# A change to a kernel

A Trainium2 kernel in raw Bass. Each change is traced through the code before it is run; then its result is given, and at the end why.

## The inputs

From the reference program:

~~~python
D_MODEL = 1024
BATCH = 1
SEQ = 512
DEPTH = 2
GRID_W = 64
CTX_LEN = 256
HEAD_DIM = 64
ROPE_THETA = 10000.0
EPS = 1e-6
Q_BLOCK = 128
A_Q_HEADS = 8
A_KV_HEADS = 2
A_WIDTH = A_Q_HEADS * HEAD_DIM
A_KV_WIDTH = A_KV_HEADS * HEAD_DIM
B_WIDTH = D_MODEL // 2
B_WINDOWS = (2, 4, 8, 16)
B_GROUPS = len(B_WINDOWS)
B_GROUP_W = B_WIDTH // B_GROUPS
EVEN_IN = A_WIDTH + 2 * A_KV_WIDTH + B_WIDTH
EVEN_MIX = A_WIDTH + B_WIDTH
C_Q_HEADS = 16
C_KV_HEADS = 4
C_WIDTH = C_Q_HEADS * HEAD_DIM
C_KV_WIDTH = C_KV_HEADS * HEAD_DIM
ODD_IN = C_WIDTH + 2 * C_KV_WIDTH
WINDOW = 128
N_SIDE = WINDOW // Q_BLOCK
BAND_BLOCKS = 2 * N_SIDE + 1
BAND_LEN = BAND_BLOCKS * Q_BLOCK
FFN_HIDDEN = int(math.ceil(8 * D_MODEL / 3 / 256)) * 256
N_EVEN = (DEPTH + 1) // 2
N_ODD = DEPTH // 2
NORM_EPS = 1e-6
A_HEADS = 8
A_NOPE = 64
A_ROPE = 32
A_KV_RANK = 128
A_V_DIM = 64
A_SCALE = (A_NOPE + A_ROPE) ** -0.5
IDX_HEADS = 8
IDX_DIM = 64
TOPK_MAX = 256
B_HEADS = 4
B_QK_DIM = 64
C_HEADS = 16
def setup_inputs(seed=0):
    out = dict(first_inputs(seed))
    for name, value in second_inputs(seed + 1).items():
        if name != "x":
            out[name + "_2"] = value
    return out
def setup_inputs(seed=0):
    import zlib
    import numpy as np
    out = dict(_drawn_inputs(seed))
    spreads = {}
    factors = {'g_pre_mix': 2.685,
     'we_q_gain': 8.0,
     'we_k_gain': 8.0,
     'wo_sink': 64.0,
     'norm_mix_2': 6.447,
     'norm_ffn_2': 6.014,
     'norm_final_2': 8.096,
     'ev_kv_gain_2': 8.0,
     'ev_lambda_2': 7.579,
     'ev_subln_2': 8.0,
     'od_cmp_pe_2': 4.639}
    for name, (base, spread) in spreads.items():
        noise = np.random.default_rng([zlib.crc32(name.encode()), seed]).standard_normal(out[name].shape)
        drawn = base * np.exp(spread * noise) if base else spread * noise
        out[name] = __import__('jax').numpy.asarray(drawn.astype(out[name].dtype))
    for name, factor in factors.items():
        out[name] = (out[name] * factor).astype(out[name].dtype)
    return out
~~~

## The kernel

This version passes the check below. Parts that the changes do not touch are left out, as marked.

~~~python
import math
from contextlib import ExitStack, contextmanager
import numpy as np
import concourse.bass as bass
from concourse import mybir
F32 = mybir.dt.float32
F32R = mybir.dt.float32r
BF16 = mybir.dt.bfloat16
ALU = mybir.AluOpType
ACT = mybir.ActivationFunctionType
AX = mybir.AxisListType
P = 128
D = 1024
DC = D // P
SEQ = 512
CTX = 256
TOK = SEQ + CTX
QT = SEQ // P
HD = 64
# ... lines 20 to 35 left out
class Chain:
    def __init__(self, eng, sem):
        self.eng, self.sem, self.n, self.i, self.per, self.base = eng, sem, 0, None, 0, 0
# ... lines 39 to 44 left out
    def link(self, ins):
        self.eng.wait_ge(self.sem, self.mark(ins))
# ... lines 47 to 59 left out
    def __init__(self, nc, ctx):
        self.nc, self.ctx, self.total = nc, ctx, {}
        self.sems = {}
        self.counted = []
        self.slab_count = 0
        self.side_in = 0
        self.base0 = -(-nc.sbuf_base // 64) * 64
        self.stages = []
        self.row_uses = {}
# ... lines 69 to 86 left out
    def at(self, name, shape, dt, offset):
        return self.nc.alloc_sbuf_tensor_at(name, shape, dt, offset=self.base0 + offset)
# ... lines 89 to 91 left out
    def __init__(self, kit):
        self.kit = kit
        self.prev = self.next = None
        kit.stages.append(self)
# ... lines 96 to 106 left out
    def __init__(self, kit):
        super().__init__(kit)
        kit.reserve("w_lo_ready", 2)
        kit.reserve("idx_relu", 4)
        kit.reserve("idx_acc", 2)
        kit.reserve("slab_mm", 2)
        kit.reserve("psum_free0", 1)
        kit.reserve("psum_free1", 1)
        kit.reserve("o_free", 2)
# ... lines 116 to 121 left out
    def __init__(self, kit, cols, shift, groups, hi, lo):
        self.kit, self.cols, self.shift, self.groups, self.hi, self.lo = kit, cols, shift, groups, hi, lo
        self.T = groups[-1][1]
        self.b = {n: kit.reserve(n, c) for n, c in (("pre_hi", DC), ("pre_lo", DC), ("mean_ready", 1), ("r_ready", 1))}
# ... lines 126 to 138 left out
        at = slice(c, c + 1) if isinstance(c, int) else bass.ds(c, 1)
# ... lines 140 to 144 left out
        at = slice(c, c + 1) if isinstance(c, int) else bass.ds(c, 1)
# ... lines 146 to 153 left out
class Modulation(Stage):
    TILES = 16
    def __init__(self, kit, w, cols_in, x_in, consts_in, rest_in, masks):
        super().__init__(kit)
        self.w, self.cols_in, self.x_in, self.consts_in, self.rest_in, self.masks = w, cols_in, x_in, consts_in, rest_in, masks
        for name in ("cols_in", "x_in", "consts_in", "rest_in", "silu_0", "silu_c", "mod_mm", "mod_row", "mod_turn", "mod_done", "x_sq", "x_acc"):
            kit.sem(name)
        for c in range(DC):
            kit.sem(f"mod_in{c}")
        self.pre = Pre(kit, kit.scale_mix[:, 0], kit.shift_mix[:, 0], X_CTX, kit.h_hi, kit.h_lo)
# ... lines 164 to 167 left out
        for dst, src in self.cols_in:
            sp.dma_start(dst, src).then_inc(k.sems["cols_in"], 16)
        chunk(0)
        for dst, src in self.x_in:
# ... lines 172 to 174 left out
        for dst, src in self.consts_in:
# ... lines 176 to 178 left out
        for dst, src in self.rest_in:
# ... lines 180 to 185 left out
    def scalar(self, act, chain):
# ... lines 187 to 201 left out
        act.activation(k.mod_sb[:], k.ps[:, 7, :], ACT.Copy).then_inc(k.sems["mod_row"], 1)
# ... lines 203 to 208 left out
    def tensor(self, pe):
        k = self.kit
        pe.wait_ge(k.sems["silu_c"], 1)
        for c in range(DC):
# ... lines 213 to 216 left out
            if c == 5:
                pe.wait_ge(k.sems["x_acc"], DC - 1)
                means(pe, k, 4, k.n_acc, TOK).then_inc(k.sems["mean_ready"], 1)
# ... lines 220 to 224 left out
    def vector(self, dve, chain):
        k = self.kit
        for c in range(1, DC):
# ... lines 228 to 230 left out
            dve.tensor_tensor(k.n_acc[:], k.n_acc[:], k.x_sq[:, c % 2], ALU.add).then_inc(k.sems["x_acc"], 1)
        dve.wait_ge(k.sems["consts_in"], 16 * len(self.consts_in))
        dve.wait_ge(k.sems["mod_turn"], 1)
        tiles = lambda t: t[:, 0:self.TILES, :].rearrange("p (j b) m -> p j b m", b=4)
# ... lines 235 to 242 left out
def modulated(k, dve, l, name, groups):
    part = ("shift_mix", "scale_mix", "gate_mix", "shift_ffn", "scale_ffn", "gate_ffn").index(name)
    gain = (None, 0, 1, None, 2, 3)[part]
    dst = (k.shift_mix, k.scale_mix, k.gate_mix, k.shift_ffn, k.scale_ffn, k.gate_ffn)[part]
# ... lines 247 to 255 left out
class ModRows:
    def __init__(self, kit, w, first, count, per, groups, parts, gated=False):
        self.kit, self.w, self.first, self.per, self.groups, self.parts = kit, w, first, per, groups, parts
        self.turns, self.ops = count // per, per * len(groups)
        self.double = not gated
        self.b_done = kit.reserve("mrow_done", self.turns)
        self.b_op = kit.reserve("mrow_op", self.turns * self.ops)
        self.uses = {}
        for s in range(2 if self.double else 1):
            for q in range(per):
                self.uses[s, q] = kit.row_uses.get((s, q), 0)
                kit.row_uses[s, q] = self.uses[s, q] + (self.turns // 2 if self.double else self.turns)
                kit.sem(f"mrow_in{s}{q}")
# ... lines 269 to 288 left out
    def finish(self, dve, chain):
        k = self.kit
        at = slice(self.first, self.first + self.turns * self.per)
# ... lines 292 to 311 left out
    chain.link(act.activation(out, mean, ACT.Ln, bias=k.eps[:, 0:1]))
    return act.activation(out, out, ACT.Exp, scale=-0.5)
class Gate(Stage):
    def __init__(self, kit, groups, cols, norm_cols, shift, hi, lo):
        super().__init__(kit)
        self.groups, self.cols, self.T = groups, cols, groups[-1][1]
        kit.stages[-2].feed()
        self.b = {n: kit.reserve(n, c) for n, c in (("y_mean", 1), ("y_rstd", 1), ("gate_t", DC), ("gate_x", DC), ("sq_ready", DC), ("sq_used", DC - 1))}
        self.pre = Pre(kit, norm_cols, shift, groups, hi, lo)
# ... lines 321 to 326 left out
        means(pe, k, 4, k.n_sq[:, c % 2], self.T, c == 0, c == DC - 1).then_inc(k.sems["sq_used"] if c < DC - 1 else k.sems["mean_ready"], 1)
    def scalar(self, act, chain):
# ... lines 329 to 338 stand in the diff
            self.pre.act_hi(act, c)
            if c >= 2:
# ... lines 341 to 343 left out
    def vector(self, dve, chain):
# ... lines 345 to 347 left out
        for c in range(DC):
# ... lines 349 to 354 left out
            dve.tensor_tensor(k.x[:, c, :T], k.x[:, c, :T], k.n_t[:, c % 2, :T], ALU.add).then_inc(k.sems["gate_x"], 1)
# ... lines 356 to 361 left out
    def __init__(self, kit, src, cols, dst):
        super().__init__(kit)
        self.src, self.cols, self.dst, self.T = src, cols, dst, SEQ
        kit.stages[-2].feed()
        self.b = {n: kit.reserve(n, 1) for n in ("y_mean", "y_rstd")}
# ... lines 367 to 380 left out
class Linear(Stage):
    def __init__(self, kit, w, hi, lo, groups, mode, dst=None, segs=None, side=None, rows=None, norm=None, post=None):
        super().__init__(kit)
        self.rows, self.norm, self.post = rows, norm, post
        self.side, self.feeds = side, False
        self.w, self.hi, self.lo, self.mode, self.dst = w, hi, lo, mode, dst
        self.tokens = groups
        self.M, self.KT, self.T = w.shape[0], w.shape[2] // P, groups[-1][1]
        self.shifted = norm is not None and norm.shift is not None
        self.halves = self.shifted and self.T == SEQ
        self.groups = [(0, SEQ // 2), (SEQ // 2, SEQ + 2)] if self.halves else [(0, SEQ), (SEQ, TOK + 2)] if self.shifted else groups
        self.segs = segs or [(0, self.M, 1.0)]
        M = self.M
        self.n0 = kit.slab_count
        kit.slab_count += M
        self.b_hi = kit.reserve("w_hi_ready", M)
        self.b_lo = kit.reserve("w_lo_ready", M)
        self.b_mm = kit.reserve("slab_mm", M)
        for e in range(2):
            kit.reserve(f"psum_free{e}", (M + 1) // 2 if self.slot(0) == e else M // 2)
            kit.sem(f"raw_in{e}")
        self.b_silu = kit.reserve("silu_ready", M // 2 if mode == "gated" else 0)
        self.b_act = kit.reserve("act_ready", M // 2 if mode == "gated" else 0)
        self.b_su = kit.reserve("silu_used", M // 2 if mode == "gated" else 0)
        self.b_gate = kit.reserve("gate_in", M // 2 if mode == "gated" else 0)
        self.b_ev = kit.reserve("evicted", 2 * M if self.shifted and mode == "copy" else 0)
        if post:
            self.feed()
# ... lines 409 to 418 left out
    def square(self, act, m, e):
        k, T = self.kit, self.T
        act.activation(k.f_sq[:, e % 2, :T].unsqueeze(1), self.tile(m), ACT.Square, scale=D ** -0.5).then_inc(k.sems["sq_ready"], 1)
    def tile(self, m):
        return self.dst[:, bass.ds(m, 1) if not isinstance(m, int) else slice(m, m + 1), :self.T]
    def slot(self, e):
# ... lines 425 to 439 left out
    def sync(self, sp):
        k = self.kit
        def load(m, i, e):
            s = self.slot(e)
            sp.wait_ge(k.sems["w_lo_ready"], m + (self.b_lo - 1))
            sp.dma_start(k.w_raw[:, s, 0:self.KT * P], (self.w[bass.ds(m, 1)] if not isinstance(m, int) else self.w[m:m + 1]).rearrange("o p n -> p (o n)")).then_inc(k.sems[f"raw_in{s}"], 16)
        self.slabs(sp, load)
    def high(self, act, m, i, e):
        k, s = self.kit, self.slot(e)
        act.wait_ge(k.sems[f"raw_in{s}"], self.turn(i, e) * 16 + 16)
        act.wait_ge(k.sems["slab_mm"], m + (self.b_mm - 1))
        act.activation(k.w_hi[:, s, 0:self.KT * P], k.w_raw[:, s, 0:self.KT * P], ACT.Copy).then_inc(k.sems["w_hi_ready"], 1)
# ... lines 452 to 454 left out
    def empty(self, eng, scale, m, e):
        k, s, T = self.kit, self.slot(e), self.T
        eng.wait_ge(k.sems["slab_mm"], m + (self.b_mm + 1))
        dst, src = self.tile(m), self.main(s).unsqueeze(1)
        if self.norm:
            r = k.n_r[:, :T].unsqueeze(1)
            if self.shifted:
                eng.tensor_scalar(k.b_col[:, e % 2, :], self.shift_sums(s), scale, None, ALU.mult).then_inc(k.sems["evicted"], 1)
# ... lines 463 to 487 left out
        eng.tensor_tensor(k.n_acc[:, :T], k.n_acc[:, :T], k.f_sq[:, e % 2, :T], ALU.add).then_inc(k.sems["sq_used"], 1)
# ... lines 489 to 557 left out
    def two(self, pe, order):
        k, left, begun, low = self.kit, [sum(1 for x in order if isinstance(x, tuple) and x[0] == e) for e in range(2)], set(), set()
        for step in order:
# ... lines 561 to 563 left out
            e, part, c = step
# ... lines 565 to 578 left out
    def tensor(self, pe):
# ... lines 580 to 631 left out
        if a and a.mode == "gated":
            made = lambda n: (lambda: pe.wait_ge(k.sems["act_ready"], a.b_act + n))
# ... lines 634 to 640 left out
    def vector(self, dve, chain):
# ... lines 642 to 644 left out
        if self.mode == "gated":
# ... lines 646 to 648 left out
            with chain.loop(self.M // 2, 4 + (2 if self.shifted else 0)) as p:
# ... lines 650 to 672 left out
                dve.tensor_tensor(k.act_lo[:, at, :T], k.f_t[:, :T].unsqueeze(1), k.act_hi[:, at, :T].bitcast(F32), ALU.subtract).then_inc(k.sems["act_ready"], 1)
# ... lines 674 to 691 left out
class Rope(Stage):
    def __init__(self, kit, t, m0, m1, rot, table, hi=None, lo=None, lo0=0, T=SEQ):
        super().__init__(kit)
        self.t, self.m0, self.n, self.rot, self.table = t, m0, m1 - m0, rot, table
        self.hi, self.lo, self.lo0, self.T = hi, lo, lo0, T
        self.b_mm = kit.reserve("rot_mm", self.n)
        self.b_c = kit.reserve("rot_cos", self.n)
        self.b_a = kit.reserve("rot_sum", self.n)
        self.b_h = kit.reserve("rot_hi", self.n if lo is not None else 0)
        self.b_d = kit.reserve("rot_done", self.n if lo is not None else 0)
    def turns(self, eng, body, chain=None, per=0):
# ... lines 703 to 709 left out
    def at(self, m, first=None):
        first = self.m0 if first is None else first
        return bass.ds(m + first, 1) if not isinstance(m, int) else slice(first + m, first + m + 1)
# ... lines 713 to 721 left out
    def gpsimd(self, pool, chain):
        k = self.kit
        def body(m, e):
            self.before(pool, "rot_sum", self.b_a, m, 2)
            pool.tensor_tensor(k.rot_c[:, e % 2, :].unsqueeze(1), self.t[:, self.at(m), 0:SEQ], self.table[:, 0, :].unsqueeze(1), ALU.mult).then_inc(k.sems["rot_cos"], 1)
        self.turns(pool, body)
    def scalar(self, act, chain):
# ... lines 729 to 731 left out
        def body(m, e):
# ... lines 733 to 736 left out
            act.activation(self.hi[:, self.at(m), 0:T], k.rot_q[:, e % 2, 0:T].unsqueeze(1), ACT.Copy).then_inc(k.sems["rot_hi"], 1)
        self.turns(act, body, chain if T > SEQ else None, 1)
    def vector(self, dve, chain):
# ... lines 740 to 744 left out
        def body(m, e):
# ... lines 746 to 749 left out
            if self.lo is None:
                dve.tensor_tensor(self.t[:, self.at(m), 0:SEQ], k.rot_s[:].unsqueeze(1), k.rot_c[:, e % 2, :].unsqueeze(1), ALU.add).then_inc(k.sems["rot_sum"], 1)
            else:
                self.before(dve, "rot_done", self.b_d, m, 2)
                dve.tensor_tensor(k.rot_q[:, e % 2, 0:SEQ], k.rot_s[:], k.rot_c[:, e % 2, :], ALU.add).then_inc(k.sems["rot_sum"], 1)
# ... lines 755 to 771 left out
class Transposes(Stage):
    def __init__(self, kit, batches):
        super().__init__(kit)
        self.batches = batches
        self.b_t = kit.reserve("tp_ready", len(batches))
        self.b_f = kit.reserve("tp_free", len(batches))
        self.b_h = kit.reserve("tp_hi", sum(1 for b in batches if b[3]))
# ... lines 779 to 782 left out
        for n, (blocks, parts, _, _) in enumerate(self.batches):
# ... lines 784 to 789 left out
    def scalar(self, act, chain):
        k, h = self.kit, 0
        for n, (_, parts, _, high) in enumerate(self.batches):
            if high:
                act.wait_ge(k.sems["tp_ready"], self.b_t + n + 1)
                high(act, k.ps[0:parts, self.bank(n), :]).then_inc(k.sems["tp_hi"], 1)
    def vector(self, dve, chain):
        k, h = self.kit, 0
        for n, (_, parts, out, high) in enumerate(self.batches):
            if high:
                h += 1
                dve.wait_ge(k.sems["tp_hi"], self.b_h + h)
            else:
# ... lines 803 to 809 stand in the diff
        self.slots_qk, self.by_qk, self.by_max = (2, 2, 2) if self.wide else (4, 3, 2)
        self.queries = queries
# ... lines 812 to 818 stand in the diff
        self.ca = [int(tr) for *_, tr in self.units]
        self.cb = [int(tr and len(tiles(qi)) > 1) for _, qi, _, _, tr in self.units]
        n = J * self.U
# ... lines 822 to 828 stand in the diff
                with eng.Fori(0, self.J - 1) as j:
                    body(j, False)
            else:
                with chain.loop(self.J - 1, per) as j:
# ... lines 833 to 837 left out
    def steps(self, eng, unit, batch, chain=None, per=0):
        U, Z = self.U, self.Z
# ... lines 840 to 855 left out
    def g(self, j, u, name, plus=0):
        return j * self.U + (u + self.b[name] + plus)
# ... lines 858 to 860 left out
    def gb(self, j, n, name, plus=0):
        return j * self.B + (n + self.b[name] + plus)
    def sc(self, u, n):
        s = u % self.slots_qk
# ... lines 865 to 872 stand in the diff
                for a in range(2):
                    half = 64 * (a ^ part)
# ... lines 875 to 886 stand in the diff
        def qk(j, u):
            a, qi, n, i, tr = self.units[u]
            if self.queries and (u == 0 or self.units[u - 1][2] != n):
                pe.wait_ge(S["q_staged"], j * (4 * self.B) + (self.b_q + 4 * n + 4))
            self.scores(pe, self.sc(u, 1024 if self.wide else 512), j, a, qi).then_inc(S["scores_ready"], 1)
        def turn_round(j, u):
# ... lines 893 to 895 left out
            pe.wait_ge(S["prepared"], self.g(j, u, "prepared", 1))
# ... lines 897 to 911 left out
        def output(j, n, i):
            if i == self.Z:
                return
            if i == 0:
                pe.wait_ge(S["pt_a"], self.gt(j, self.Z * (n + 1), "pt_a"))
                pe.wait_ge(S["pt_b"], self.gt(j, self.Z * (n + 1), "pt_b"))
                pe.wait_ge(S["o_free"], self.gb(j, n, "o_free", -1))
            products = self.pv(pe, k.ps[:, 6 + n % 2, :], j, n)
            part = lambda i: len(products) * i // self.Z // 2 * 2 if i < self.Z else len(products)
            for product in products[part(i):part(i + 1)]:
                ins = product()
            if i == self.Z - 1:
                ins.then_inc(S["pv_ready"], 1)
# ... lines 925 to 927 left out
    def vector(self, dve, chain):
        k, S = self.kit, self.kit.sems
# ... lines 930 to 938 left out
        def prepare(j, u):
# ... lines 940 to 942 left out
            if self.sink:
                chain.link(dve.tensor_tensor(k.den[:, u % 2, 0:1], den, k.sink_exp[:, u % 2, 0:1], ALU.add))
                den = k.den[:, u % 2, 0:1]
# ... lines 946 to 954 stand in the diff
            if there(self.by_max):
                neg_max(j + (u + self.by_max) // self.U, (u + self.by_max) % self.U)
            if there(1):
                prepare(j + (u + 1) // self.U, (u + 1) % self.U)
            if tr:
                s0 = self.slots(n, qi)
                dve.wait_ge(S["tr_a"], self.gt(j, u, "tr_a", 1))
# ... lines 962 to 969 stand in the diff
        prepare(0, 0)
        pm, fm = self.marks
        per = self.U * ((2 if self.sink else 0)) + sum((1 + pm(u)) if self.prepare is not None else 0 for u in range(self.U)) + fm * self.B
# ... lines 973 to 975 left out
    def scalar(self, act, chain):
        k, S = self.kit, self.kit.sems
# ... lines 978 to 986 left out
        def unit(j, u, there):
# ... lines 988 to 990 left out
            if tr and nt > na:
                s0 = self.slots(n, qi)
                act.wait_ge(S["tr_b"], self.gt(j, u, "tr_b", 1))
                act.activation(self.turned(n, a, s0 + na, s0 + nt, i), k.ps[:, 5, 0:(nt - na) * P].rearrange("p (t c) -> p t c", c=P), ACT.Copy).then_inc(S["pt_b"], 1)
            elif tr:
                act.wait_ge(S["tr_a"], self.gt(j, u, "tr_a", 1))
            else:
                act.wait_ge(S["prepared"], self.g(j, u, "prepared", 2))
# ... lines 999 to 1008 stand in the diff
class PadKeys(Stage):
    def __init__(self, kit, jobs):
        super().__init__(kit)
        self.jobs = jobs
    def scalar(self, act, chain):
        for dst, hi, lo in self.jobs:
# ... lines 1015 to 1017 left out
        for dst, hi, lo in self.jobs:
# ... lines 1019 to 1021 left out
        for dst, hi, lo in self.jobs:
# ... lines 1023 to 1025 left out
    def __init__(self, kit, dst, src):
        super().__init__(kit)
        self.dst, self.src = dst, src
# ... lines 1029 to 1036 left out
    def __init__(self, kit, loads, wait=True):
        super().__init__(kit)
        self.wait = wait
        self.loads = loads
        self.b = kit.side_in
        kit.side_in += 16 * len(loads)
        kit.sem("side_in")
    def scalar(self, act, chain):
        for dst, src in self.loads:
# ... lines 1046 to 1049 left out
    def __init__(self, kit, steps):
        super().__init__(kit)
        self.steps = steps
    def vector(self, dve, chain):
        self.steps(dve, chain)
class HeadNorm(Stage):
    def __init__(self, kit, tiles, n, T):
        super().__init__(kit)
        self.tiles, self.n, self.T, self.g = tiles, n, T, P // n
        self.block = kit.block2[:, 0:P:HD] if n == HD else kit.ones[:, 0:1]
        c = len(tiles)
        self.b = {s: kit.reserve(s, m) for s, m in (("hn_sq", c), ("hn_sum", c), ("hn_std", 1), ("hn_rstd", 1), ("hn_spread", c), ("hn_done", c))}
    def col(self, i, q):
        at = (i * (self.T // P) + q) * self.g
        return slice(at, at + self.g)
    def scalar(self, act, chain):
        k, S, T = self.kit, self.kit.sems, self.T
        for i, (t, _) in enumerate(self.tiles):
# ... lines 1068 to 1070 left out
        act.wait_ge(S["hn_sum"], self.b["hn_sum"] + len(self.tiles))
        n = self.col(len(self.tiles), 0).start
        act.activation(k.hn_col[:, 0:n], k.ps[:, 0, 0:n], ACT.Sqrt, bias=k.eps[:, 0:1], scale=1.0 / self.n).then_inc(S["hn_std"], 1)
    def tensor(self, pe):
        k, S, T = self.kit, self.kit.sems, self.T
# ... lines 1076 to 1081 left out
        for i in range(len(self.tiles)):
            if i >= 2:
                pe.wait_ge(S["hn_done"], self.b["hn_done"] + i - 1)
            spread_columns(pe, k, self.spread(i), k.hn_rcol[:, self.col(i, 0).start:self.col(i + 1, 0).start], self.g, T).then_inc(S["hn_spread"], 1)
    def spread(self, i):
        return flat(self.kit.ps[:, 2 + 2 * (i % 2):4 + 2 * (i % 2)])
    def vector(self, dve, chain):
        k, S, T = self.kit, self.kit.sems, self.T
# ... lines 1090 to 1092 left out
        for i, (t, gain) in enumerate(self.tiles):
            dve.wait_ge(S["hn_spread"], self.b["hn_spread"] + i + 1)
            dve.scalar_tensor_tensor(t, t, gain, self.spread(i)[:, :T], ALU.mult, ALU.mult).then_inc(S["hn_done"], 1)
class Products(Stage):
    def __init__(self, kit, jobs):
        super().__init__(kit)
        self.jobs = jobs
        self.b_m = kit.reserve("job_mm", len(jobs))
        self.b_f = kit.reserve("job_free", len(jobs))
        self.b_h = kit.reserve("job_hi", sum(1 for j in jobs if j[2]))
    def tensor(self, pe):
        k, S = self.kit, self.kit.sems
        for n, (mms, out, high) in enumerate(self.jobs):
# ... lines 1106 to 1110 left out
    def scalar(self, act, chain):
        k, S = self.kit, self.kit.sems
        for n, (_, out, high) in enumerate(self.jobs):
            if high:
                act.wait_ge(S["job_mm"], self.b_m + n + 1)
                high(act, k.ps[:, 2 * (n % 2):2 * (n % 2) + 2]).then_inc(S["job_hi"], 1)
    def vector(self, dve, chain):
        k, S, h = self.kit, self.kit.sems, 0
        for n, (_, out, high) in enumerate(self.jobs):
# ... lines 1120 to 1150 left out
class Indexer(Stage):
    def __init__(self, kit, iq0, ik):
        super().__init__(kit)
        self.iq0, self.ik = iq0, ik
        self.J, self.U = 4, 8
        n = self.J * self.U
        self.b = {s: kit.reserve(s, c) for s, c in (("iq_staged", self.J), ("scores_ready", n), ("idx_relu", n), ("idx_acc", n))}
# ... lines 1158 to 1181 left out
    def vector(self, dve, chain):
        k, b = self.kit, self.b
        chain.link(dve.memset(k.iscore[:], 0.0))
        with dve.Fori(0, self.J) as j:
            for u in range(self.U):
# ... lines 1187 to 1191 left out
                dve.scalar_tensor_tensor(k.iscore[:, qi, 0:n], k.rel[:, u % 2, 0:n], k.iw[:, qi, at], k.iscore[:, qi, 0:n], ALU.mult, ALU.add).then_inc(k.sems["idx_acc"], 1)
# ... lines 1193 to 1195 left out
        for qi in range(1, QT):
# ... lines 1197 to 1215 left out
        for qi in range(1, QT):
# ... lines 1217 to 1219 left out
class CmpAttend(Stage):
    def __init__(self, kit, q0):
        super().__init__(kit)
        self.q0 = q0
        self.b = {s: kit.reserve(s, 8) for s in ("cs_mm", "cs_sub", "cs_exp", "cs_p", "cs_tr", "cs_pa", "cs_pb", "cs_pv", "cs_out")}
# ... lines 1225 to 1227 left out
        k, b, S = self.kit, self.b, self.kit.sems
# ... lines 1229 to 1262 left out
    def vector(self, dve, chain):
        k, b, S = self.kit, self.b, self.kit.sems
        bc = lambda ap: ap.unsqueeze(2).to_broadcast([P, 8, 32])
        v3 = lambda ap: ap.rearrange("p (u n) -> p u n", n=32)
        def shift(n):
# ... lines 1268 to 1270 left out
            dve.tensor_tensor(v3(k.c_s[:, n % 2]), s, bc(k.c_m[:]), ALU.add).then_inc(S["cs_sub"], 1)
            dve.wait_ge(S["cs_sub"], b["cs_sub"] + n + 1)
        def normalise(n):
# ... lines 1274 to 1279 left out
            dve.tensor_tensor(v3(k.c_p[:, n % 2]), v3(k.c_e[:, n % 2]), bc(k.c_r[:, 16:24]), ALU.mult).then_inc(S["cs_p"], 1)
# ... lines 1281 to 1291 left out
        k, b, S = self.kit, self.b, self.kit.sems
        dve.wait_ge(S["cs_pv"], b["cs_pv"] + n + 1)
        dve.tensor_copy(k.o_t[:, n, :], k.ps[:, 6 + n % 2, :]).then_inc(S["cs_out"], 1)
    def scalar(self, act, chain):
        k, b, S = self.kit, self.b, self.kit.sems
# ... lines 1297 to 1302 left out
        for n in range(8):
# ... lines 1304 to 1306 left out
            act.activation(k.c_pt[0:32, 2 * (n % 2) + 1, :], k.ps[0:32, 5, :], ACT.Copy).then_inc(S["cs_pb"], 1)
class Doubled(Stage):
    def __init__(self, kit, src, dst):
        super().__init__(kit)
        self.src, self.dst = src, dst
        kit.dma_count("doubled", 4)
# ... lines 1313 to 1318 left out
class Split(Stage):
    def __init__(self, kit, tiles, in_place=False, chunks=()):
        super().__init__(kit)
        self.chunks = list(chunks)
        self.tiles, self.in_place = tiles, in_place
        self.b = kit.reserve("split_hi", len(tiles))
        self.b_lo = kit.reserve("split_lo", len(tiles))
    def scalar(self, act, chain):
        k, S = self.kit, self.kit.sems
        for n, (src, hi, lo) in enumerate(self.tiles):
# ... lines 1329 to 1335 left out
            act.activation(hi, src, ACT.Copy).then_inc(S["split_hi"], 1)
# ... lines 1337 to 1340 left out
        k, S = self.kit, self.kit.sems
# ... lines 1342 to 1345 left out
    def __init__(self, kit, out, src):
        super().__init__(kit)
        self.out, self.src = out, src
        kit.sem("stored")
# ... lines 1350 to 1353 left out
    def __init__(self, kit, act_part):
        super().__init__(kit)
        self.act_part = act_part
    def scalar(self, act, chain):
        self.act_part(act, chain)
def memory(kit):
    H, A, Y, TMP, W, C = 24576, 73856, 123008, 147584, 159872, 184448
    k, at = kit, kit.at
# ... lines 1362 to 1384 left out
    k.qkv2, k.qkv2_hi = at("qkv2", [P, 26, SEQ], F32, A), at("qkv2_hi", [P, 26, SEQ], F32R, A)
    k.probs = at("probs", [P, 2, TOK], F32, H)
    k.pt6 = at("pt6", [P, 2, 2, 6, 256], F32, H + 6144)
    k.pt4 = at("pt4", [P, 2, 2, 4, 256], F32, H + 6144)
# ... lines 1389 to 1396 stand in the diff
    k.split_t = at("split_t", [P, 2, SEQ], F32, H + 8192)
    k.hn_sq = at("hn_sq", [P, 2, TOK], F32, H)
    k.lo_0 = at("lo_0", [P, 5, TOK], F32R, A + 30720)
    k.mean = at("mean", [P, 4, TOK], F32, A + 46080)
# ... lines 1401 to 1403 left out
    k.v_tok0 = at("v_tok0", [P, 6, P], F32, A + 79232)
    k.lo_1 = at("lo_1", [P, 8, SEQ], F32R, A + 36864)
    k.lo_k1 = at("lo_k1", [P, 2, TOK], F32R, A + 53248)
    k.o_t1 = at("o_t1", [P, 8, SEQ], F32, A + 59392)
    k.v_tok = at("v_tok", [P, 6, 256], F32, A + 75776)
# ... lines 1409 to 1419 left out
    k.lo_3 = at("lo_3", [P, 12, SEQ], F32R, A + 43008)
# ... lines 1421 to 1434 left out
    k.ident, k.ones, k.rot_a, k.rot_b, k.block2 = (small(n, [P, P]) for n in ("ident", "ones", "rot_a", "rot_b", "block2"))
# ... lines 1436 to 1453 left out
    k.sink, k.neg_sink = small("sink", [P, 16]), small("neg_sink", [P, 16])
# ... lines 1455 to 1460 left out
    k.rinv = small("rinv", [P, 16])
# ... lines 1462 to 1478 left out
def split_out(k, h, chunk, cols, scale=None):
    T, (h_hi, h_lo) = cols, h
    s = scale if scale is not None else 1.0
    def high(act, psum):
        return act.activation(h_hi[:, chunk, T[0]:T[1]], psum, ACT.Copy, scale=s)
# ... lines 1484 to 1489 left out
def plan(k, d):
    ds = lambda j, at=0, n=1: slice(at + j, at + j + n) if isinstance(j, int) else bass.ds(j + at, n)
# ... lines 1492 to 1502 left out
    def rows(first, count, per, groups, parts, gated=False):
        return ModRows(k, d["w_mod_rows"], first, count, per, groups, parts, gated)
    def ffn(l, groups, h, norm, beside={}, post=None):
        for c, (c0, c1) in enumerate(FFN_CHUNKS):
# ... lines 1507 to 1514 left out
    def queries(hi, lo, tile, lo_tile, col0=0, width=256):
        def of(j, n):
            c = slice(col0 + width * n, col0 + width * n + width)
            return hi[:, ds(j, tile), c], lo[:, ds(j, lo_tile), c]
        return of
    def stacked_scores(pe, s, a, q0, keys, regions, masks=()):
        for c, t0, width in regions:
            for part in range(2):
                ins = pe.matmul(s[:, c:c + width], k.qs[:, a, q0:q0 + P], keys[:, part, t0:t0 + width], start=(part == 0), stop=(part == 1 and not masks), skip_group_check=True)
# ... lines 1524 to 1544 stand in the diff
    in_ha = lambda c: (k.ha[0][:, c, :], k.ha[1][:, c, :])
    no_marks = (lambda u: 0, 0)
    def v_batches(src, dst, tiles, col):
        made = []
# ... lines 1549 to 1558 left out
    Rope(k, k.qkv, 0, 5, k.rot_a[:], k.table[:, 0], k.qkv_hi, k.lo_0, 0, TOK)
    Transposes(k, v_batches(lambda t: k.qkv[:, 5, t * P:(t + 1) * P], k.v_tok0, list(range(6)), 0))
    PadKeys(k, [(k.keys[0], k.qkv_hi[:, 4, :], k.lo_0[:, 4, :])])
    o0 = k.qkv[:, 6:10, :]
# ... lines 1563 to 1576 stand in the diff
            for i, (t0, t1) in enumerate(X_CTX):
                yield pe.matmul(ps[:, i, 0:t1 - t0], k.w_pool[:, g, :], k.mean[:, g, t0:t1], start=True, stop=True)
        high, low = split_out(k, (k.h_hi, k.h_lo), 4 + g, (0, TOK), k.pool_scale[:, g:g + 1])
        return (mms, lambda dve, chain, ps: low(dve, flat(ps)[:, 0:TOK]), lambda act, ps: high(act, flat(ps)[:, 0:TOK]))
# ... lines 1581 to 1596 left out
    window_terms = lambda n: ([(0, 4, 0, 256), (1, 5, 0, 256), (2, 0, 0, 256), (3, 1, 0, 256), (4, 2, P, 256)] if n == 0 else
                              [(1, 2, 0, 256), (2, 3, 0, 256), (3, 4, 0, 256), (4, 5, 0, 256), (0, 1, 0, P)])
    PadKeys(k, [(k.keys[grp], k.qkv_hi[:, 8 + grp, :], k.lo_k1[:, grp, :]) for grp in range(2)])
    def scores_window(pe, s, j, a, qi, grp):
        tiles, regions, masks = window_tiles(qi), [], []
# ... lines 1602 to 1610 left out
        return stacked_scores(pe, s, a, qi * P, k.keys[grp][:, a], regions, masks)
    for grp in range(2):
        def sinks(j, a, grp=grp):
# ... lines 1614 to 1621 stand in the diff
    g = Gate(k, X_ONLY, k.gate_mix[:, 1], k.scale_ffn[:, 1], k.shift_ffn[:, 1, 0:1], k.h_hi, k.h_lo)
    ffn(1, X_ONLY, (k.h_hi, k.h_lo), g.pre)
    g = Gate(k, X_ONLY, k.gate_ffn[:, 1], k.gains2[:, 0], None, *k.ha)
    Linear(k, d["ev_in"][0:8], *k.ha, X_ONLY, "copy", k.qkv2[:, 0:8], [(0, 1, 1.0), (1, 2, A_SCALE), (2, 3, HD ** -0.5), (3, 4, 8 ** -0.5), (4, 8, 1.0)], norm=g.pre)
# ... lines 1626 to 1655 left out
    def whole_pv(v, head):
        def pv(pe, o, j, n):
# ... lines 1658 to 1715 left out
        Step(k, lambda act, chain, kind=kind: act.activation(
            k.gel[:, :, 0:CMP_N], k.ps[:, 0, 0:P].rearrange("p (g n) -> p g n", n=32)[:, :, 0:CMP_N], ACT.Gelu_apprx_tanh,
            bias=k.pe_term[:, kind:kind + 1]))
# ... lines 1719 to 1725 left out
    padded = lambda i: (k.keys4[i % 3], k.qkv2_hi[:, key_tiles[i][0], :], k.lo_3[:, key_tiles[i][1], :])
    PadKeys(k, [padded(i) for i in range(3)])
    for kind, v_tok, gate in ((0, k.vs_tok, 1), (1, k.vw_tok, 2)):
# ... lines 1729 to 1746 stand in the diff
    ffn(3, X_ONLY, k.hb, pre)
    Norm(k, k.x, k.gains2[:, 4], k.final)
    Store(k, d["out"], k.final[:])
def uv_job(k, c, w_in):
# ... lines 1751 to 1755 left out
    high, low = split_out(k, k.ha, c, (0, SEQ))
# ... lines 1757 to 1787 left out
def build(nc, d):
    with ExitStack() as ctx:
        k = Kit(nc, ctx)
        memory(k)
        k.ps = ctx.enter_context(nc.psum_tensor("ps", [P, 8, 512], F32))
        plan(k, d)
        names = ("pe", "act", "dve", "pool")
        done = {n: k.sem("met_" + n) for n in names}
# ... lines 1796 to 1798 left out
        def meet(eng, name, n):
            eng.drain().then_inc(done[name], 1)
            if name == "pe" and k.stages[n].next:
                return
            for other in names:
                if other != name:
                    eng.wait_ge(done[other], n + 1)
        @block.sync
        def _(sp):
# ... lines 1808 to 1810 left out
        def _(pe):
# ... lines 1812 to 1815 left out
        def _(act):
# ... lines 1817 to 1821 left out
        def _(dve):
# ... lines 1823 to 1827 left out
        def _(pool):
# ... lines 1829 to 1886 left out
def layout(i):
# ... lines 1888 to 1906 left out
    two = lambda v: np.concatenate([v, v])
# ... lines 1908 to 1914 left out
    at = np.cumsum([0, 512, 256, 128, 32, 512, 64, 8, 512, 512, 512])
    part = lambda n, times=1: rep(np.arange(at[n], at[n + 1]), times)
# ... lines 1917 to 1936 left out
        both = np.stack([slabs(g), slabs(u)], 1).reshape(2 * FC, P, D)
        for c, (c0, c1) in enumerate(FFN_CHUNKS):
# ... lines 1939 to 1952 left out
~~~

## The check

Each version is built for the chip and then run in the instruction-level simulator with its race detector on. The run must end, and the outputs must be finite and agree with the reference within bounds. A version can fail by a data race, a semaphore race, a deadlock, NaN or inf, wrong values, a read of memory that it has not written, or a refusal by the build. The simulator fills memory that was never written with NaN and refuses most reads of bytes that still belong to an earlier tile.

## Change 1, to the kernel above

~~~diff
--- before.py
+++ after.py
@@ -329,10 +329,10 @@
         k, T, b = self.kit, self.T, self.b
         act.activation(k.ln_eps[:], k.eps[:], ACT.Ln)
         self.next.high(act, 0, 0, 0)
+        self.next.high(act, 1, 0, 1)
         act.wait_ge(k.sems["y_mean"], b["y_mean"] + 1)
         r = flat(k.ps[:, 6:8])[:, :T]
         inverse_root(act, chain, k, r, r).then_inc(k.sems["y_rstd"], 1)
-        self.next.high(act, 1, 0, 1)
         self.pre.act_shift(act, chain)
         for c in range(DC):
             act.wait_ge(k.sems["gate_x"], b["gate_x"] + c + 1)
@@ -803,7 +803,7 @@
                 dve.wait_ge(k.sems["tp_ready"], self.b_t + n + 1)
             out(dve, k.ps[0:parts, self.bank(n), :]).then_inc(k.sems["tp_free"], 1)
 class Attend(Stage):
-    def __init__(self, kit, J, batches, scores, tiles, slots, pv, prepare, marks, finish, pt, spread=False, sink=None, unroll=False, queries=None):
+    def __init__(self, kit, J, batches, scores, tiles, slots, pv, prepare, marks, finish, pt, scaled=False, sink=None, unroll=False, queries=None):
         super().__init__(kit)
         self.pt, self.unroll = pt, unroll or J <= 2
         self.wide = max(len(tiles(unit[1])) for batch in batches for unit in batch) * P > 512
@@ -812,7 +812,7 @@
         self.b_q = kit.reserve("q_staged", 4 * J * len(batches) if queries else 0)
         self.J, self.batches, self.scores = J, batches, scores
         self.tiles, self.slots, self.pv, self.prepare, self.marks, self.finish = tiles, slots, pv, prepare, marks, finish
-        self.spread, self.sink = spread, sink
+        self.scaled, self.sink = scaled, sink
         self.units = [(a, qi, n, i, tr) for n, batch in enumerate(batches) for a, qi, i, tr in batch]
         self.U, self.B, self.Z = len(self.units), len(batches), len(batches[0])
         assert self.U % 2 == 0 and self.B % 2 == 0
@@ -822,7 +822,7 @@
         self.b = {s: kit.reserve(s, c) for s, c in (
             ("scores_ready", n), ("neg_max", n), ("probs_ready", n), ("prepared", n), ("tr_a", J * sum(self.ca)), ("tr_b", J * sum(self.cb)),
             ("pt_a", J * sum(self.ca)), ("pt_b", J * sum(self.cb)), ("pv_ready", J * self.B), ("o_free", J * self.B),
-            ("spread_ready", J * self.B * int(spread)))}
+            ("rinv_ready", n * int(scaled)))}
     def turns(self, eng, body, chain=None, per=0):
         if not self.unroll:
             if chain is None:
@@ -865,8 +865,13 @@
         return flat(self.kit.ps[:, 2 * s:2 * s + 2])[:, :n] if self.wide else self.kit.ps[:, s, :n]
     def gpsimd(self, pool, chain):
         k = self.kit
-        if not self.queries:
+        if not self.scaled:
             return
+        def normal(j, u):
+            a, qi, *_ = self.units[u]
+            p = k.probs[:, u % 2, 0:len(self.tiles(qi)) * P]
+            pool.wait_ge(k.sems["rinv_ready"], self.g(j, u, "rinv_ready", 1))
+            pool.tensor_tensor(p, p, k.rinv[:, u:u + 1].to_broadcast([P, len(self.tiles(qi)) * P]), ALU.mult).then_inc(k.sems["prepared"], 1)
         def move(j, n):
             for part, src in enumerate(self.queries(j, n)):
                 width = src.shape[-1]
@@ -875,12 +880,17 @@
                     pool.tensor_copy(k.qs[half:half + 64, a:a + 1, 256 * n:256 * n + width], src[64 * a:64 * a + 64]).then_inc(k.sems["q_staged"], 1)
         for n in range(self.B):
             move(0, n)
+        pool.wait_ge(k.sems["q_staged"], self.b_q + 4 * self.B)
         def turn(j, last):
             for n in range(self.B):
-                u = self.Z * (n + 1)
+                for u in range(self.Z * n, self.Z * (n + 1)):
+                    normal(j, u)
                 if not last:
+                    u = self.Z * (n + 1)
+                    pool.wait_ge(k.sems["prepared"], self.g(j, u, "prepared"))
                     pool.wait_ge(k.sems["scores_ready"], self.g(j, u, "scores_ready"))
                     move(j + 1, n)
+                    pool.wait_ge(k.sems["q_staged"], j * (4 * self.B) + (self.b_q + 4 * (self.B + n + 1)))
         self.turns(pool, turn)
     def tensor(self, pe):
         k, S = self.kit, self.kit.sems
@@ -946,9 +956,10 @@
             chain_ins = dve.reciprocal(k.rinv[:, u:u + 1], den)
             if self.prepare is not None:
                 chain.link(chain_ins)
-                dve.wait_ge(S["prepared"], self.g(j, u, "prepared"))
+                if not self.scaled:
+                    dve.wait_ge(S["prepared"], self.g(j, u, "prepared"))
                 chain_ins = self.prepare(dve, chain, j, u, a, qi, k.probs[:, u % 2, 0:len(self.tiles(qi)) * P], k.rinv[:, u:u + 1])
-            chain_ins.then_inc(S["prepared"], 1)
+            chain_ins.then_inc(S["rinv_ready" if self.scaled else "prepared"], 1)
         def unit(j, u, there):
             a, qi, n, i, tr = self.units[u]
             na = (len(self.tiles(qi)) + 1) // 2
@@ -962,8 +973,7 @@
                 dve.tensor_copy(self.turned(n, a, s0, s0 + na, i), k.ps[:, 4, 0:na * P].rearrange("p (t c) -> p t c", c=P)).then_inc(S["pt_a"], 1)
         def output(j, n, i):
             if i == self.Z:
-                done = "spread_ready" if self.spread else "pv_ready"
-                dve.wait_ge(S[done], self.gb(j, n, done, 1))
+                dve.wait_ge(S["pv_ready"], self.gb(j, n, "pv_ready", 1))
                 self.finish(dve, chain, k.ps[:, 6 + n % 2, :], j, n).then_inc(S["o_free"], 1)
         for u in range(self.by_max):
             neg_max(0, u)
@@ -999,10 +1009,7 @@
             if there(2):
                 exp(j + (u + 2) // self.U, (u + 2) % self.U)
         def output(j, n, i):
-            if i == self.Z - 1 and self.spread:
-                act.wait_ge(S["pv_ready"], self.gb(j, n, "pv_ready", 1))
-                act.wait_ge(S["o_free"], self.gb(j, n, "o_free"))
-                act.activation(k.spread[:], k.ps[:, 6 + n % 2, 256:512], ACT.Copy).then_inc(S["spread_ready"], 1)
+            pass
         exp(0, 0)
         exp(0, 1)
         self.steps(act, unit, output)
@@ -1389,8 +1396,6 @@
     k.qs = at("qs", [P, 2, SEQ], F32R, H + 30720)
     k.keys = [at(f"keys{n}", [P, 2, 2, TOK], F32R, o) for n, o in enumerate((H + 34816, W + 8192))]
     k.keys4 = [at(f"keys4{n}", [P, 2, 2, SEQ], F32R, o) for n, o in enumerate((H + 34816, W + 8192, W + 16384))]
-    k.spread = at("spread", [P, 256], F32, H + 47104)
-    k.part = at("part", [P, 256], F32, H + 48128)
     k.rot_c = at("rot_c", [P, 2, SEQ], F32, W + 8192)
     k.rot_s = at("rot_s", [P, SEQ], F32, W + 12288)
     k.rot_q = at("rot_q", [P, 2, TOK], F32, W + 14336)
@@ -1524,21 +1529,16 @@
         for c, mask in masks:
             ins = pe.matmul(s[:, c:c + P], k.ident_b, mask, start=False, stop=True, skip_group_check=True)
         return ins
-    def pair_pv(v, terms, pt, units):
+    def pair_pv(v, terms, pt):
         def pv(pe, o, j, n):
-            made = [lambda i=i, a=a: pe.matmul(o[64 * a:64 * a + 64, 256 + i * P:256 + (i + 1) * P],
-                                               k.rinv[:, units(n, a, i):units(n, a, i) + 1].to_broadcast([P, HD]), k.ident[:],
-                                               start=True, stop=True, skip_group_check=True)
-                    for i in range(2) for a in range(2)]
-            return made + [lambda i=i, a=a, slot=slot, t=t, c0=c0, c1=c1: pe.matmul(
+            return [lambda i=i, a=a, slot=slot, t=t, c0=c0, c1=c1: pe.matmul(
                 o[64 * a:64 * a + 64, c0:c1], v(a, t), pt[:, n % 2, a, slot, c0:c1], start=(i == 0), stop=True, skip_group_check=True)
                 for i, (slot, t, c0, c1) in enumerate(terms(n)) for a in range(2)]
         return pv
-    def times_spread(dst):
+    def put(dst):
         def finish(dve, chain, o, j, n):
-            return dve.tensor_tensor(dst(j, n), o[:, 0:256].unsqueeze(1), k.spread[:].unsqueeze(1), ALU.mult)
+            return dve.tensor_copy(dst(j, n), o[:, 0:256].unsqueeze(1))
         return finish
-    unit4 = lambda n, a, i: 4 * n + 2 * i + a
     causal_tiles = lambda qi: list(range(qi + 1))
     causal_terms = lambda n: [(t, t, P if t == 2 * n + 1 else 0, 256) for t in range(2 * n + 2)]
     in_h = lambda c, n: (k.h_hi[:, c, 0:n], k.h_lo[:, c, 0:n])
@@ -1563,14 +1563,14 @@
     Attend(k, 4, [four(0), four(1)],
            lambda pe, s, j, a, qi: stacked_scores(pe, s, a, qi * P, k.keys[0][:, a], [(0, 0, SEQ), (SEQ, SEQ, CTX)]),
            lambda qi: list(range(6)), lambda n, qi: 0,
-           pair_pv(lambda a, t: k.v_tok0[:, t, a * HD:(a + 1) * HD], lambda n: [(t, t, 0, 256) for t in range(6)], k.pt6, unit4),
-           None, no_marks, times_spread(lambda j, n: o0[:, ds(j), 256 * n:256 * n + 256]), k.pt6, spread=True,
+           pair_pv(lambda a, t: k.v_tok0[:, t, a * HD:(a + 1) * HD], lambda n: [(t, t, 0, 256) for t in range(6)], k.pt6),
+           None, no_marks, put(lambda j, n: o0[:, ds(j), 256 * n:256 * n + 256]), k.pt6, scaled=True,
            queries=queries(k.qkv_hi, k.lo_0, 0, 0))
     Attend(k, 2, [four(0), four(1)],
            lambda pe, s, j, a, qi: stacked_scores(pe, s, a, qi * P, k.keys[0][:, a], [(0, SEQ, CTX)]),
            lambda qi: [4, 5], lambda n, qi: 0,
-           pair_pv(lambda a, t: k.v_tok0[:, t, a * HD:(a + 1) * HD], lambda n: [(0, 4, 0, 256), (1, 5, 0, 256)], k.pt6, unit4),
-           None, no_marks, times_spread(lambda j, n: o0[:, 2 * j + n:2 * j + n + 1, SEQ:TOK]), k.pt6, spread=True,
+           pair_pv(lambda a, t: k.v_tok0[:, t, a * HD:(a + 1) * HD], lambda n: [(0, 4, 0, 256), (1, 5, 0, 256)], k.pt6),
+           None, no_marks, put(lambda j, n: o0[:, 2 * j + n:2 * j + n + 1, SEQ:TOK]), k.pt6, scaled=True,
            queries=lambda j, n: (k.qkv_hi[:, 2 * j + n:2 * j + n + 1, SEQ:TOK], k.lo_0[:, 2 * j + n:2 * j + n + 1, SEQ:TOK]))
     def pool_job(g):
         def mms(pe, ps):
@@ -1614,8 +1614,8 @@
             at = dsx(j, 1, 8 * grp + 4 * a, 1)
             return k.neg_sink[:, at], k.sink[:, at]
         Attend(k, 4, [four(0), four(1)], lambda pe, s, j, a, qi, grp=grp: scores_window(pe, s, j, a, qi, grp), window_tiles, lambda n, qi: int(qi == 3),
-               pair_pv(lambda a, t, grp=grp: k.v_tok[:, t, (2 * grp + a) * HD:(2 * grp + a + 1) * HD], window_terms, k.pt6, unit4),
-               None, no_marks, times_spread(lambda j, n, grp=grp: k.o_t1[:, ds(j, 4 * grp), 256 * n:256 * n + 256]), k.pt6, spread=True, sink=sinks,
+               pair_pv(lambda a, t, grp=grp: k.v_tok[:, t, (2 * grp + a) * HD:(2 * grp + a + 1) * HD], window_terms, k.pt6),
+               None, no_marks, put(lambda j, n, grp=grp: k.o_t1[:, ds(j, 4 * grp), 256 * n:256 * n + 256]), k.pt6, scaled=True, sink=sinks,
                queries=queries(k.qkv_hi, k.lo_1, 4 * grp, 4 * grp))
     Split(k, [(k.o_t1[:, m, :], *in_h(m, SEQ)) for m in range(8)], chunks=range(8))
     Linear(k, d["wo_out"], k.h_hi, k.h_lo, X_ONLY, "copy", k.y)
@@ -1729,18 +1729,17 @@
         for grp in range(2):
             def gated(dve, chain, j, u, a, qi, probs, rinv, grp=grp, gate=gate):
                 return dve.tensor_tensor(rinv, rinv, k.gates[:, qi, dsx(j, 3, (8 * grp + 4 * a) * 3 + gate, 1)], ALU.mult)
-            def add_spread(dve, chain, o, j, n, grp=grp):
+            def add_out(dve, chain, o, j, n, grp=grp):
                 dst = k.o_t[:, ds(j, 4 * grp), 256 * n:256 * n + 256]
-                chain.link(dve.tensor_tensor(k.part[:], o[:, 0:256], k.spread[:], ALU.mult))
-                return dve.tensor_tensor(dst, dst, k.part[:].unsqueeze(1), ALU.add)
+                return dve.tensor_tensor(dst, dst, o[:, 0:256].unsqueeze(1), ALU.add)
             def scores(pe, s, j, a, qi, grp=grp, keys=k.keys4[(2 * kind + grp) % 3]):
                 n = (qi + 1) * P
                 return stacked_scores(pe, s, a, qi * P, keys[:, a], [(0, 0, n)], [(n - P, k.causal)])
             if (kind, grp) == (1, 1):
                 PadKeys(k, [padded(3)])
             Attend(k, 4, [four(0), four(1)], scores, causal_tiles, lambda n, qi: 0,
-                   pair_pv(lambda a, t, grp=grp, v_tok=v_tok: v_tok[:, t, (2 * grp + a) * HD:(2 * grp + a + 1) * HD], causal_terms, k.pt4, unit4),
-                   gated, (lambda u: 0, 1), add_spread, k.pt4, spread=True, queries=queries(k.qkv2_hi, k.lo_3, 4 * grp, 4 * grp))
+                   pair_pv(lambda a, t, grp=grp, v_tok=v_tok: v_tok[:, t, (2 * grp + a) * HD:(2 * grp + a + 1) * HD], causal_terms, k.pt4),
+                   gated, (lambda u: 0, 0), add_out, k.pt4, scaled=True, queries=queries(k.qkv2_hi, k.lo_3, 4 * grp, 4 * grp))
     Split(k, [(k.o_t[:, m, :], *in_ha(m)) for m in range(8)], chunks=range(8))
     pre = Pre(k, k.gains2[:, 3], None, X_ONLY, *k.hb)
     Linear(k, d["od_out"], *k.ha, X_ONLY, "add", k.x, post=pre)
~~~

### Trace

1. The diff, in order.
 - Gate.scalar: `self.next.high(act, 1, 0, 1)` moves ahead of the `y_mean` wait (w_raw, w_hi slot of slab 1; raw_in, slab_mm, w_hi_ready).
 - Attend.__init__: `spread` becomes `scaled`; `spread_ready` (J*B) becomes `rinv_ready` (n = J*U).
 - Attend.gpsimd: new `normal` multiplies probs by rinv in place; three self-waits are added; the early return tests `scaled`.
 - Attend.vector: reciprocal or prepare now raises `rinv_ready`; one `prepared` wait is skipped; finish waits on `pv_ready`.
 - Attend.scalar: the spread copy and its waits on `pv_ready` and `o_free` go.
 - memory: `spread` and `part` go.
 - pair_pv loses four products; `put` and `add_out` replace the spread finishes; marks go from 1 to 0; the call sites follow.

2. Gate. For m = 1, `high` waits `slab_mm >= 1 + b_mm - 1 = b_mm`, which means every slab before this Linear is done. Can that circle back through ACT? `y_mean` is a mean over the fed Linear's output, so it needs that Linear's last slab evicted, hence its `slab_mm`. The new wait is therefore implied by the wait it now precedes. `raw_in` needs SP's load of m = 1, which waits `w_lo_ready >= b_lo`, all earlier low parts; the last slab's product itself uses that low part. The overwritten w_hi slot was last read by a slab counted in `slab_mm`, and by the low subtraction counted in `w_lo_ready`, which the load awaits. What `slabs` puts on SP between the two loads is left out. In the printed lines nothing in the move depends on `y_rstd`.

3. Operands of `normal`. probs is F32 SBUF `[P, len*128]`, rinv is an F32 SBUF column broadcast along the free dimension, and the output is probs. No PSUM operand is involved, so the Trainium skill's ban on GPSIMD touching PSUM is met. Each core works on its own 16 partitions. For U = 8, `k.rinv[:, u:u + 1]` stays within 16 columns. The width equals the slice DVE passes to prepare, so the access stays within the unit's tiles.

4. Read after write for probs and rinv. ACT's exp raises probs_ready, and the denominator reaches DVE's `dve.reciprocal(k.rinv[:, u:u + 1], den)`; the DVE wait line is left out, but den comes from that exp. DVE raises `rinv_ready`, and pool waits `g(j, u, "rinv_ready", 1)` = j*8 + u + b + 1. First trip: b+1. (1,3): b+12. Last (3,7): b+32 = b + n. One increment is made per unit, by one FIFO engine. With `gated`, `chain.link(chain_ins)` completes the reciprocal before rinv is multiplied in place, and the product carries the increment. Both factors are in rinv before pool reads it.

5. Downstream. Pool raises `prepared`, and PE's `pe.wait_ge(S["prepared"], self.g(j, u, "prepared", 1))` precedes the transpose, so PE turns normalised values. In a scaled Attend only pool increments `prepared`: the DVE line picks one name or the other. The total remains n per Attend, so later bases agree.

6. Could a slot be overwritten early? exp(u+2) reuses probs slot u%2. ACT first waits `tr_b` or `tr_a` of u, raised by PE after `prepared`, which followed pool's access. den slot u%2 is covered by the same chain through the reciprocal. rinv column u is rewritten at (j+1,u), after DVE's `tr_a` waits for far earlier units, which pass through pool's increment too. Both orders are transitive over semaphores.

7. Pool's self-waits. Before the loop, `q_staged >= b_q + 4B`: two moves of four copies give 8 = 4B. In turn j after batch n: `4B*j + b_q + 4(B+n+1)`. At j=0, n=0 this is b_q+12, and 8+4 have been issued. At j=2, n=1 it is 16+b_q+16 = b_q+32, and 8+8+8+8 have been issued. `prepared` at u = Z(n+1) asks j*8+4 or j*8+8, exactly the normals issued. The last turn skips the moves but runs every normal.

8. Does placing normals and moves on one queue close a cycle? PE's lookahead is 3 (2 when wide), so qk(j+1,0) comes at unit (j,5) or (j,6) and needs move(j+1,0). That move needs normals (j,0..3) and scores through unit 3, all earlier than PE's position. qk(j+1,4) at (j+1,1) or (j+1,2) needs move(j+1,1), which needs normals (j,4..7). PE has already awaited those in its transposes. normal(j+1,0) queues behind move(j+1,1), which needs only scores of turn j. DVE calls prepare(u+1) before waiting `tr_a` of u, so normal(u) never waits for its own transpose. No cycle forms.

9. The removed ACT `pv_ready` wait is the sharpest question: ACT writes the second half of `pt[:, n%2]` in batch n of the next turn, and PE's pv(j,n) reads it. ACT still waits `tr_b` of the new unit before that copy. The Trainium skill says matmuls start and complete in program order, so a `tr_b` increment implies that pv products issued earlier have read pt. `output` spreads pv(j,n) over parts 0..Z-1, during the following batch, before the batch that reuses the slot. The body of `steps` is left out, so the exact position of the last part is inferred; pv slicing itself is unaltered. DVE's half has the same PE order. `spread` had no other printed reader, so the `o_free` wait that guarded it is no longer owed.

10. pv slicing with fewer products. Six tiles give 12: cuts 0,2,6,8,12. Two tiles give 4: cuts 0,0,2,2,4. Is `ins` undefined when a part is empty? `ins.then_inc` runs only at i = Z-1, where the part is [2:4]. Window gives 10: 0,2,4,6,10. Causal n=1 gives 8: 0,2,4,6,8. In each list the first term covers columns 0:256 with start=True, one per 64-row half, in separate quadrants. Columns 256:512 are no longer read.

11. Finishes. `put` copies `o[:, 0:256].unsqueeze(1)`, [P,1,256], to the same shape. `add_out` has one PSUM and one SBUF input, legal on VectorE, and each (j,n) has its own dst. DVE waits `pv_ready` +1, and `o_free` still gates PE's reuse of banks 6 and 7. ACT no longer reads those banks.

12. Chain counts. `add_spread` made one link per batch and `add_out` makes none, so fm = 0 fits. Per unit, prepare gives 1, matched by the single `chain.link(chain_ins)`; `gated` makes no link.

13. Arithmetic: (P·rinv) transposed then times V equals the earlier scaled product, sink and gate included. Could an Attend with queries lack `scaled`? All the printed calls with `queries=` set it; the whole_pv calls are left out, which remains an open point.

14. Every new count matches and each moved access is ordered. The riskiest access is pool's in-place write of probs, closed by PE's `prepared` wait; next is the ACT write to pt, closed by `tr_b` and PE order. The forecast is a pass.

Verdict before the run: it passes the check (chance of passing: 84 in 100).

### Result

The version passed the check. It also gave the right result on a Trainium2 chip.

## Why change 1 passed

A near version failed with a data race:

~~~text
RaceCondition: Serialization hazard (Pool instruction with Q7 core 0 reading SBUF partitions 64-79 then Pool instruction with Q7 core 4 reading SBUF partitions 64-79): the earlier instruction is Pool instruction #31 and engine Pool is only synchronized with Pool instructions through #27 when the current instruction issues; two Q7 cores both reading, or both writing, the same 16 SBUF partitions at the same time can corrupt data and hang the Pool engine (seen on trn2 hardware). Make the Pool engine wait for the earlier instruction's completion before it issues the current one.
Earlier instruction:
[cut]
~~~

From that version to this one:

~~~diff
--- before.py
+++ after.py
@@ -881,4 +881,5 @@
         for n in range(self.B):
             move(0, n)
+        pool.wait_ge(k.sems["q_staged"], self.b_q + 4 * self.B)
         def turn(j, last):
             for n in range(self.B):
@@ -887,6 +888,8 @@
                 if not last:
                     u = self.Z * (n + 1)
+                    pool.wait_ge(k.sems["prepared"], self.g(j, u, "prepared"))
                     pool.wait_ge(k.sems["scores_ready"], self.g(j, u, "scores_ready"))
                     move(j + 1, n)
+                    pool.wait_ge(k.sems["q_staged"], j * (4 * self.B) + (self.b_q + 4 * (self.B + n + 1)))
         self.turns(pool, turn)
     def tensor(self, pe):
~~~

The risky place is the Pool queue, where `normal` on 128 partitions now alternates with the 64-partition copies of `move`. The rule comes from the message: two Q7 cores reading, or both writing, the same 16 SBUF partitions at once can corrupt data and hang Pool, so Pool must wait for the earlier instruction. The Trainium skill adds that consecutive Pool instructions are no barrier between cores.

Cores count from an operand's start. The copy from `src[64 * a:64 * a + 64]` with a = 1 starts at 64, so core 0 reads partitions 64-79; `normal` starts at 0, so core 4 reads them. That is the message's pair, a copy followed by a `normal`. The near version lacked the `q_staged` waits that separate them. Which of the two sites #31 belongs to is not named; the opening moves are likely.

The `prepared` wait covers the opposite order, `normal` then copy; no run of a version lacking only that wait is shown. Copies alone do not clash: with starts at 0 or 64, core k always serves 16k or 64+16k. The kernel before the change ran only these copies in Attend's Pool body.

The counts are complete: 4B = 8 opening copies, then four per later move, and only Pool raises either semaphore in a scaled Attend.

The trace in hindsight. Step 7 came nearest: it recounted the three self-waits correctly (8, then b_q+12, up to b_q+32), but treated them only as counts and a deadlock risk, never asking what they protect. Step 3 applied the 16-partition map to `normal`, where it holds, and did not set it against the copies that start at 64. So the forecast rested on sound dataflow and cycle checks (4 to 10) while the Q7-core hazard went unexamined.

Step 2 rested on the left-out `slabs`, step 4 on a left-out DVE wait, step 9 on the left-out `steps` body, and step 13 left the whole_pv calls open. The pass settles these for the version that passed.

To carry over. When a change mixes Pool instructions whose operands start at different partitions on one queue, work out which Q7 core serves each 16-partition block, and check that a completion wait separates them in both orders.
